# A change to a kernel

A Trainium2 kernel in raw Bass for eight cores. Each change is traced through the code before it is run; then its result is given, and at the end why.

## The inputs

From the reference program:

~~~python
D_MODEL = 1024
BATCH = 8
SEQ = 2048
DEPTH = 2
HEAD_DIM = 64
CONV_CH = D_MODEL // 4
LRU_WIDTH = D_MODEL // 4
LRU_HEADS = LRU_WIDTH // HEAD_DIM
ATT_WIDTH = D_MODEL // 2
ATT_HEADS = ATT_WIDTH // HEAD_DIM
D_MIX = CONV_CH + LRU_WIDTH + ATT_WIDTH
D_IN_PROJ = 2 * CONV_CH + 2 * LRU_WIDTH + 3 * ATT_WIDTH
IN_SPLITS = (CONV_CH, 2 * CONV_CH, 2 * CONV_CH + LRU_WIDTH, 2 * CONV_CH + 2 * LRU_WIDTH,
             2 * CONV_CH + 2 * LRU_WIDTH + ATT_WIDTH, 2 * CONV_CH + 2 * LRU_WIDTH + 2 * ATT_WIDTH)
CONV_KERNEL = 31
LRU_CONV_KERNEL = 4
LRU_C = 8.0
DILATED_PATTERNS = ((128, 1), (512, 4), (2048, 16))
ROPE_THETA = 10000.0
N_MEM = 256
MEM_HEADS = 4
MEM_HEAD_DIM = D_MODEL // MEM_HEADS
D_FF = 2816
FFN_CONV_KERNEL = 3
EPS = 1e-6
def setup_inputs(seed: int = 0) -> dict:
    key = jax.random.key(seed)
    ks = iter(jax.random.split(key, 40))
    L = DEPTH
    f32 = jnp.float32
    def nrm(shape, fan_in):
        return jax.random.normal(next(ks), shape, f32) * (fan_in ** -0.5)
    def gain(shape):
        return 1.0 + 0.05 * jax.random.normal(next(ks), shape, f32)
    def bias(shape):
        return 0.02 * jax.random.normal(next(ks), shape, f32)
    x = jax.random.normal(next(ks), (BATCH, SEQ, D_MODEL), f32)
    mem = jax.random.normal(next(ks), (BATCH, N_MEM, D_MODEL), f32)
    u = jax.random.uniform(next(ks), (L, LRU_WIDTH), f32, 0.9, 0.999)
    a0 = u ** (1.0 / LRU_C)
    lru_lambda = jnp.log(a0) - jnp.log1p(-a0)
    blk = LRU_WIDTH // LRU_HEADS
    return {
        "x": x,
        "mem": mem,
        "g_mix_pre": gain((L, D_MODEL)),
        "w_in": nrm((L, D_MODEL, D_IN_PROJ), D_MODEL),
        "conv_w": nrm((L, CONV_KERNEL, CONV_CH), CONV_KERNEL),
        "conv_b": bias((L, CONV_CH)),
        "conv_ln_g": gain((L, CONV_CH)),
        "conv_ln_b": bias((L, CONV_CH)),
        "lru_conv_w": nrm((L, LRU_CONV_KERNEL, LRU_WIDTH), LRU_CONV_KERNEL),
        "lru_conv_b": bias((L, LRU_WIDTH)),
        "lru_w_a": nrm((L, LRU_HEADS, blk, blk), blk),
        "lru_b_a": bias((L, LRU_WIDTH)),
        "lru_w_i": nrm((L, LRU_HEADS, blk, blk), blk),
        "lru_b_i": bias((L, LRU_WIDTH)),
        "lru_lambda": lru_lambda,
        "w_out": nrm((L, D_MIX, D_MODEL), D_MIX),
        "g_mix_post": gain((L, D_MODEL)),
        "g_mem_pre": gain((L, D_MODEL)),
        "g_mem_kv": gain((L, D_MODEL)),
        "w_mem_q": nrm((L, D_MODEL, D_MODEL), D_MODEL),
        "w_mem_kv": nrm((L, D_MODEL, 2 * D_MODEL), D_MODEL),
        "w_mem_o": nrm((L, D_MODEL, D_MODEL), D_MODEL),
        "g_mem_post": gain((L, D_MODEL)),
        "g_ffn_pre": gain((L, D_MODEL)),
        "w_up": nrm((L, D_MODEL, 2 * D_FF), D_MODEL),
        "ffn_conv_w": nrm((L, FFN_CONV_KERNEL, 2 * D_FF), FFN_CONV_KERNEL),
        "ffn_conv_b": bias((L, 2 * D_FF)),
        "w_down": nrm((L, D_FF, D_MODEL), D_FF),
        "g_ffn_post": gain((L, D_MODEL)),
    }
~~~

## The kernel

This version passes the check below. Parts that the changes do not touch are left out, as marked.

~~~python
import contextlib
import numpy as np
import concourse.bass as bass
import concourse.mybir as mybir
from concourse.bass_utils import run_bass_kernel_spmd
F32 = mybir.dt.float32
BF16 = mybir.dt.bfloat16
AF = mybir.ActivationFunctionType
ALU = mybir.AluOpType
S = 2048
D = 1024
NL = 2
TB = 512
NTB = 4
NMEM = 256
DFF = 2816
NGC = 22
HT = 1024
# ... lines 19 to 24 left out
               ("conv_ln_b", 2), ("lru_conv_w", 8), ("lru_conv_b", 2), ("lru_b_a", 2), ("lru_b_i", 2),
               ("lru_lambda", 2), ("ffn_conv_w", 132), ("ffn_conv_b", 44)]:
    PC[_n] = _o
    _o += _w
NPAR = -(-_o // 8) * 8
W_IN_EXT = 2560
SEMAPHORES = ["setup_sp", "setup_pool", "masks", "xin0", "xin1", "xin2", "xin3", "xin4", "sqv", "xst0", "xst1", "xre0", "xre1", "consts", "full", "sq", "rs", "h", "x",
# ... lines 32 to 38 stand in the diff
    return slice(h * HT, (h + 1) * HT)
class Book:
    def __init__(self, handles, past):
        self.handles, self.past = handles, past
        self.count = {s: 0 for s in handles}
        self.spot = {}
        self.seen = {}
        self.bank_of, self.in_bank, self.next_bank, self.held = {}, {}, 0, {}
        self.rings, self.slot_of = {}, {}
    def hit(self, sem, *events, by=1):
        self.count[sem] += by
        for e in events:
            self.spot[e] = (sem, self.count[sem])
        return self.handles[sem], by
    def due(self, engine, *events):
        args = []
        for e in events:
            if self.past is None:
                continue
            sem, value = self.past.spot[e]
            if self.seen.get((engine, sem), 0) < value:
                self.seen[(engine, sem)] = value
                args.append((self.handles[sem], value))
        return args
    def open_tile(self, tile, banks=1, hold=False, at=None):
        b = self.next_bank if at is None else at
        while at is None and b % banks or any(b + i in self.held for i in range(banks)):
            b = (b + 1) % 8
        self.next_bank = (b + banks) % 8
        emptied = []
        for i in range(b, b + banks):
            if i in self.in_bank and ("emptied", self.in_bank[i]) not in emptied:
                emptied.append(("emptied", self.in_bank[i]))
            self.in_bank[i] = tile
            if hold:
                self.held[i] = tile
        self.bank_of[tile] = b
        return b, emptied
    def close_tile(self, tile):
        self.held = {b: t for b, t in self.held.items() if t != tile}
    def bank(self, tile):
        return self.bank_of[tile] if self.past is None else self.past.bank_of[tile]
# ... lines 81 to 88 left out
class Weave:
    def __init__(self):
        self.sides = []
    def add(self, side, delay=0, every=1):
        one = [side, delay, every]
        self.sides.append(one)
        return one
# ... lines 96 to 98 left out
    def tick(self):
        for one in list(self.sides):
            if one[1] > 0:
                one[1] -= 1
            else:
                one[1] = one[2] - 1
                self.step(one)
    def finish(self, *some):
        for one in (some or list(self.sides)):
            while one in self.sides:
                self.step(one)
class Weights:
    def __init__(self):
        self.order = []
        for l in range(NL):
# ... lines 114 to 120 stand in the diff
        self.asked = 0
    def slot(self, w):
        return self.index[w] % 4
def program(nc, bk, wts, dr, sb, psum):
    ps = [psum[:, b * TB:(b + 1) * TB] for b in range(8)]
    XH, HH, PAR, MSK, MEAN, IDENT, CST = (sb[n] for n in ("XH", "HH", "PAR", "MSK", "MEAN", "IDENT", "CST"))
    SQY, SQX, RS, WS = (sb[n] for n in ("SQY", "SQX", "RS", "WS"))
# ... lines 128 to 131 left out
    MT, MN, KM, VM, AM, BM, PM, DN, WK, WQ, WO = (sb[n] for n in ("MT", "MN", "KM", "VM", "AM", "BM", "PM", "DN", "WK", "WQ", "WO"))
# ... lines 133 to 142 left out
    def mixed(kc):
        return CA[:, kc, :] if kc < 2 else (BG[:, kc - 2, :] if kc < 4 else QT[:, kc - 4, :])
    def yt(h, c):
        return YFH[h][:, c, :] if c < 4 else YFX[0][:, c - 4, :]
    def pe_stat_y(pe, nm):
        tile = ("norm", nm)
        b, emptied = bk.open_tile(tile, 2, hold=True)
        for c in range(8):
            for w in bk.due("pe", ("consts",), ("sq", nm, c), *(emptied if c == 0 else [])):
                pe.wait_ge(*w)
            for tq in range(2):
                mm = pe.matmul(ps[b + tq], MEAN, SQY[:, bk.slot("sqy", (nm, c)), tbs(tq)], start=c == 0, stop=c == 7)
            mm.then_inc(*bk.hit("full", ("sq_used", nm, c), *([("full", tile)] if c == 7 else [])))
            yield
        bk.close_tile(tile)
    def pe_stat_x(pe, nm):
        tile = ("norm", nm)
        b, emptied = bk.open_tile(tile, 2, hold=True)
# ... lines 161 to 165 left out
                    *bk.hit("full", ("sq_used", nm, c, tq), *([("full", tile)] if c == 7 and tq == 1 else [])))
            yield
        bk.close_tile(tile)
    def act_root(act, nm, width=HT):
        tile = ("norm", nm)
        b = bk.bank(tile)
# ... lines 172 to 222 left out
    def dve_post(dve, nm, src):
# ... lines 224 to 231 left out
        for c in range(8):
# ... lines 233 to 236 left out
            dve.tensor_tensor(out=XH[h][:, c, :], in0=XH[h][:, c, :], in1=src(h, c), op=ALU.add).then_inc(
# ... lines 238 to 243 left out
        b, emptied = bk.open_tile(tile)
        s = wts.slot(w)
        for kc in range(8):
# ... lines 247 to 249 left out
        mm.then_inc(*bk.hit("full", ("full", tile), *([("w_used", w)] if used else [])))
    def pe_half(pe, tile, w, rhs, events):
        b, emptied = bk.open_tile(tile, 2)
# ... lines 253 to 258 left out
        mm.then_inc(*bk.hit("full", ("full", tile), ("w_used", w)))
# ... lines 260 to 266 left out
    def pool_feed(pool, last):
        while wts.asked <= min(last, len(wts.order) - 1):
            n = wts.asked
            w = wts.order[n]
            for x in bk.due("pool", *([("w_used", wts.order[n - 4])] if n >= 4 else [])):
                pool.wait_ge(*x)
            pool.dma_start(out=WS[:, n % 4, :, :], in_=w_source(w)).then_inc(*bk.hit("ws%d" % (n % 4), ("w", w), by=16))
            wts.asked += 1
# ... lines 275 to 279 left out
        for oc in range(8):
            pe_half(pe, ("y", l, kind, h, oc), (wname, l, h, oc), lambda kc, tq: src(kc)[:, tbs(2 * h + tq)], lambda kc: [])
            weave.tick()
    def act_y(act, l, kind, h, oc, dst, before):
# ... lines 284 to 288 left out
        act.activation(out=SQY[:, slot, :], in_=pair(bk.bank(tile)), func=AF.Square).then_inc(*bk.hit("sq", ("sq", nm, oc)))
        for w in bk.due("act", *before):
            act.wait_ge(*w)
        act.copy(out=dst(h, oc), in_=pair(bk.bank(tile))).then_inc(*bk.hit("y", tile, ("emptied", tile)))
    def act_proj_out(act, weave, l, kind, h, free):
        for oc in range(8):
# ... lines 295 to 326 left out
        b, emptied = bk.open_tile(tile)
        for kc in range(8):
# ... lines 329 to 331 left out
        mm.then_inc(*bk.hit("full", ("full", tile)))
    def act_project(act, weave, l, h):
# ... lines 334 to 337 left out
        for i in range(8):
# ... lines 339 to 344 left out
            act.copy(out=VS[:, blk % 2, :, :].rearrange("p a (c d) -> p a c d", c=3)[:, :, 0:3:2, :],
                     in_=ps[bk.bank(tile)].rearrange("p (a c d) -> p a c d", a=4, c=2)).then_inc(
                *bk.hit("vs", ("v_staged", l, blk), ("emptied", tile)))
            weave.tick()
        for ch in range(2):
            for tq in range(2):
# ... lines 351 to 355 left out
                act.activation(out=SGT[:, tq, :], in_=ps[bk.bank(tile)], func=AF.Sigmoid).then_inc(
# ... lines 357 to 359 left out
    def act_b(act, l, h, ch):
        for tq in range(2):
# ... lines 362 to 365 left out
            act.copy(out=BX[:, ch, 4 + tb * TB:4 + (tb + 1) * TB], in_=ps[bk.bank(tile)]).then_inc(
                *bk.hit("bx", ("bx", l, ch, tb), ("emptied", tile)))
        for tq in range(2):
# ... lines 369 to 372 left out
            act.activation(out=BG[:, ch, tbs(tb)], in_=ps[bk.bank(tile)], func=AF.Gelu_apprx_tanh).then_inc(
# ... lines 374 to 421 left out
    def dve_rope(dve, l, h, g, tq, qk):
        tb = 2 * h + tq
        n, slot = rotation(h, g, tq, qk)
        for i, (ab, cs) in enumerate(((0, 0), (1, 1), (0, 1), (1, 0))):
# ... lines 426 to 428 left out
            dve.tensor_tensor(out=RT[:, i, :], in0=ps[bk.bank(tile)], in1=CSN[:, tq, cs, :], op=ALU.mult).then_inc(
                *bk.hit("rope", ("rope", l, h, n, i), *([("emptied", tile)] if i >= 2 else [])))
        for ab in range(2):
# ... lines 432 to 434 left out
            dve.tensor_tensor(out=STG[h][:, slot, ab, :], in0=RT[:, 2 * ab, :], in1=RT[:, 2 * ab + 1, :],
                              op=(ALU.subtract, ALU.add)[ab]).then_inc(*bk.hit("rot", ("rot", l, h, n, ab)))
    def pool_project(pool, l):
# ... lines 438 to 441 left out
        pool.dma_start(out=WV.rearrange("p k (a c) -> p k a c", a=4), in_=dr["w_in"][l, 16:20].rearrange("a p k c -> p k a c")).then_inc(
            *bk.hit("wv", ("wv", l), by=16))
        pool.dma_start(out=IDENT, in_=dr["ident"][:, 0:128]).then_inc(*bk.hit("setup_pool", ("ident", l), by=16))
        pool.dma_start(out=EYE, in_=dr["ident"][:, 128:160]).then_inc(*bk.hit("setup_pool", ("ident", l), by=16))
        for a in range(4):
            pool.dma_start(out=GW[:, a, :], in_=dr["gw"][l, a]).then_inc(*bk.hit("gw", ("gw", l), by=16))
# ... lines 448 to 451 left out
        pool.dma_start(out=MSK.rearrange("p a t -> p (a t)"), in_=dr["msk"]).then_inc(*bk.hit("masks", ("masks", l), by=16))
        pool_feed(pool, wts.index[("in", l, 1, 1)] + 4)
        pool_mix(pool, l)
    def sp_project(sp, l, h):
        for tq in range(2):
# ... lines 457 to 463 left out
            for i, name in enumerate(("cos", "sin")):
                sp.dma_start(out=CSN[:, tq, i, :], in_=dr[name][:, tbs(tb)]).then_inc(*bk.hit("csn%d" % tq, ("csn", l, tb), by=16))
        if l == 0 and h == 0:
            for w in bk.due("sp", ("w", ("in", 0, 0, 8))):
                sp.wait_ge(*w)
            for c in range(8):
                sp.dma_start(out=XH[1][:, c, :], in_=dr["xT"][c * 128:(c + 1) * 128, hts(1)]).then_inc(
# ... lines 471 to 474 left out
        for i, (g, tq) in enumerate(GROUPS):
            for qk in range(2):
# ... lines 477 to 479 left out
                for hd in range(4):
                    for ab in range(2):
                        at = 64 * (hd % 2) + 32 * ab
                        sp.dma_start(out=(QT, KT)[qk][at:at + 32, 2 * g + hd // 2, tbs(2 * h + tq)],
                                     in_=STG[h][32 * hd:32 * hd + 32, slot, ab, :]).then_inc(*bk.hit("mv%d" % slot, ("moved", l, h, n), by=16))
# ... lines 485 to 489 left out
                sp.dma_start(out=dr["vd"][:, 128 * blk:128 * blk + 128, :].rearrange("a t c -> t a c"), in_=VS[:, blk % 2, :, :]).then_inc(
                    *bk.hit("vd%d" % (blk % 2), ("v_out", l, blk), by=16))
    def sp_store_x(sp, l, h, c):
        for w in bk.due("sp", ("x", (l - 1, "ffn_post", h), c)):
            sp.wait_ge(*w)
        sp.dma_start(out=dr["xd"][h, c], in_=XH[h][:, c, :]).then_inc(*bk.hit("xst%d" % h, ("x_stored", l, h), by=16))
# ... lines 496 to 534 left out
        b, emptied = bk.open_tile(tile, 2, at=2 * (t % 2))
# ... lines 536 to 548 left out
        mm.then_inc(*bk.hit("full", ("full", tile)))
# ... lines 550 to 578 left out
        mm.then_inc(*bk.hit("full", ("pv_done", l, u), *([("full", tile)] if t in LAST else []),
                            *([("v_used", l, p, pat)] if m == 3 and i == 1 else [])))
# ... lines 581 to 609 left out
            mm.then_inc(*bk.hit("full", ("full", tile)))
    def pe_ln(pe, l, tb, kind):
        tile = (kind, l, tb)
        b, emptied = bk.open_tile(tile, at=7)
# ... lines 614 to 617 left out
        mm.then_inc(*bk.hit("full", ("full", tile)))
# ... lines 619 to 624 left out
        b, emptied = bk.open_tile(tile, at=6)
        for w in bk.due("pe", *emptied, ("gw", l), ("ub", l, it)):
            pe.wait_ge(*w)
        pe.matmul(ps[6], GW[:, 2 * a + ch, :], UB[:, tbs(tq)], start=True, stop=True).then_inc(*bk.hit("full", ("full", tile)))
# ... lines 629 to 753 left out
    def dve_mix(dve, l):
        dve_lambda(dve, l)
        for t in range(NU + 5):
# ... lines 757 to 764 left out
            if t - 4 in LAST:
# ... lines 766 to 771 left out
                ins.then_inc(*bk.hit("attn", ("attn", l, p, m)))
# ... lines 773 to 777 left out
        for at, name in ((8, "lru_b_a"), (10, "lru_b_i"), (12, "conv_ln_g"), (14, "conv_ln_b")):
# ... lines 779 to 781 left out
    def dve_beside(dve, l, t):
        for tb in range(NTB):
            k = t - PERIOD * tb
            if k == 19:
                for ch in range(2):
                    for w in bk.due("dve", ("full", ("mean", l, tb)), ("conv", l, ch, tb), ("mean_in", l, ch, tb)):
                        dve.wait_ge(*w)
                    dve.scalar_tensor_tensor(out=AC[tb % 2][:, ch, :], in0=ps[7], scalar=-D / 256.0, in1=AC[tb % 2][:, ch, :], op0=ALU.mult,
                                             op1=ALU.add).then_inc(*bk.hit("ln", ("centred", l, ch, tb), *([("emptied", ("mean", l, tb))] if ch else [])))
# ... lines 791 to 796 left out
            if k == 27:
                for ch in range(2):
                    for w in bk.due("dve", ("silu", l, ch, tb), ("scaled", l, ch, tb)):
                        dve.wait_ge(*w)
                    dve.tensor_scalar(out=AC[tb % 2][:, ch, :], in0=AC[tb % 2][:, ch, :], scalar1=par(l, "conv_ln_g", ch),
                                      scalar2=par(l, "conv_ln_b", ch), op0=ALU.mult, op1=ALU.add).then_inc(*bk.hit("ln", ("z", l, ch, tb)))
# ... lines 803 to 813 left out
    def dve_tap(dve, l, it, j):
        ch, hf = it_at(it)
        src = BX[:, ch, 1 + j + HT * hf:1 + j + HT * hf + HT]
        if j == 0:
            for w in bk.due("dve", ("bpad", l), *[("bx", l, ch, tb) for tb in range(2 * hf + 2)], *([("ub", l, it - 1), ("iu", l, it - 1)] if it else [*stored(l, 1), *moved(l, 1)])):
                dve.wait_ge(*w)
            dve.tensor_scalar(out=U, in0=src, scalar1=par(l, "lru_conv_w", 4 * ch), scalar2=par(l, "lru_conv_b", ch),
                              op0=ALU.mult, op1=ALU.add).then_inc(*bk.hit("u", ("u", l, it, 0)))
        else:
            for w in bk.due("dve", ("u", l, it, j - 1)):
                dve.wait_ge(*w)
            dve.scalar_tensor_tensor(out=U, in0=src, scalar=par(l, "lru_conv_w", 4 * ch + j), in1=U, op0=ALU.mult, op1=ALU.add).then_inc(
                *bk.hit("u", ("u", l, it, j)))
    def dve_recur(dve, l, it, n):
# ... lines 828 to 832 left out
        elif n == 1:
# ... lines 834 to 838 left out
            dve.tensor_tensor_scan(out=T1, data0=T2, data1=T3, initial=CST[:, 16:17] if hf else 0.0, op0=ALU.mult, op1=ALU.add).then_inc(
# ... lines 840 to 846 left out
    def sp_mix(sp, l):
# ... lines 848 to 851 left out
        for h in range(2):
            for w in bk.due("sp", *done[h]):
                sp.wait_ge(*w)
            for c in range(8):
                sp.dma_start(out=XH[h][:, c, :], in_=dr["xd"][h, c] if l else dr["xT"][c * 128:(c + 1) * 128, hts(h)]).then_inc(
                    *bk.hit("xre%d" % h, ("x_back", l, h), by=16))
        for w in bk.due("sp", ("attn", l, 3, 3), ("cat", l, 1, 3)):
            sp.wait_ge(*w)
        for c in range(8):
            sp.dma_start(out=MT[:, c, :], in_=dr["memT"][c * 128:(c + 1) * 128, :]).then_inc(*bk.hit("memx", ("memx", l), by=16))
    def sp_taps(sp, l, n):
        tb, ch = n // 2, n % 2
        before = [("full", ("conv", l, ch_, tb_)) for tb_, ch_ in [((n - 3) // 2, (n - 3) % 2)] if n >= 3]
        for w in bk.due("sp", ("upad", l), *[("glu", l, ch, i) for i in range(tb + 1)], ("h", l, "mix_pre", 7, 1), *stored(l, 1), *before):
            sp.wait_ge(*w)
        for c in range(4):
            for i in range(4):
                at = 2 + i + TB * tb
                wd = TB + 28 - (i == 3)
                sp.dma_start(out=X4[32 * i:32 * i + 32, n % 3, c, 0:wd], in_=UPB[32 * c:32 * c + 32, ch, at:at + wd]).then_inc(
                    *bk.hit("xf%d" % (n % 3), ("x4", l, n), by=16))
    def sp_values(sp, l, n):
        p, pat = n // 3, (2, 0, 1)[n % 3]
        slot, prev = bk.take("vr", 5, (p, pat)) if l == 0 else (bk.slot("vr", (p, pat)), [((n - 5) // 3, (2, 0, 1)[(n - 5) % 3])] if n >= 5 else [])
        before = [("v_used", l, *key) for key in prev]
# ... lines 877 to 882 left out
        src = dr["vd"][p]
# ... lines 884 to 890 left out
        sp.dma_start(out=dst.rearrange("p (m r) c -> p m r c", m=4) if pat == 1 else dst, in_=src).then_inc(
            *bk.hit("vr%d" % slot, ("v_in", l, p, pat), by=16))
    def pe_kv_stat(pe, l):
        nm = (l, "kv", 0)
        b, emptied = bk.open_tile(("norm", nm), hold=True)
        for c in range(8):
            for w in bk.due("pe", ("sq", nm, c), *(emptied if c == 0 else [])):
                pe.wait_ge(*w)
            mm = pe.matmul(ps[b][:, 0:NMEM], MEAN, SQX[:, bk.slot("sqx", (nm, c)), 0:NMEM], start=c == 0, stop=c == 7)
            mm.then_inc(*bk.hit("full", ("sq_used", nm, c), *([("full", ("norm", nm))] if c == 7 else [])))
            if c % 2:
                if c == 7:
                    bk.close_tile(("norm", nm))
                yield
# ... lines 905 to 911 stand in the diff
        tile = (name, l, i)
        b, emptied = bk.open_tile(tile)
# ... lines 914 to 920 stand in the diff
    def pe_a(pe, l, hd, d):
        tile = ("am", l, hd, d)
        b, emptied = bk.open_tile(tile, 2)
        for dd in range(4):
            for j in (2 * hd, 2 * hd + 1):
                for w in bk.due("pe", *emptied, ("w", ("mq", l, j)), ("km", l, hd)):
                    pe.wait_ge(*w)
                mm = pe.matmul(ps[b + dd // 2][:, NMEM * (dd % 2):NMEM * (dd % 2) + NMEM], w_tile(("mq", l, j))[:, 4 * d + dd, :], KM[:, j, :],
                               start=j % 2 == 0, stop=j % 2 == 1)
        mm.then_inc(*bk.hit("full", ("full", tile), *([("w_used", ("mq", l, j)) for j in (2 * hd, 2 * hd + 1)] if d else [])))
    def pe_b(pe, l, hd, kt):
        tile = ("bm", l, 2 * hd + kt)
        b, emptied = bk.open_tile(tile, 2)
        for n in range(2):
            for j in (2 * hd, 2 * hd + 1):
                for w in bk.due("pe", *emptied, ("w", ("mo", l, j)), ("vm", l, hd)):
                    pe.wait_ge(*w)
                mm = pe.matmul(ps[b + n], VM[:, j, 128 * kt:128 * kt + 128], w_tile(("mo", l, j))[:, 4 * n:4 * n + 4, :].rearrange("p a c -> p (a c)"),
                               start=j % 2 == 0, stop=j % 2 == 1)
        mm.then_inc(*bk.hit("full", ("full", tile), *([("w_used", ("mo", l, j)) for j in (2 * hd, 2 * hd + 1)] if kt else [])))
    def pe_scores_mem(pe, weave, l, h, hd):
        for kt in range(2):
            tile = ("cs", l, h, hd, kt)
            b, emptied = bk.open_tile(tile, 2)
            at = NMEM * hd + 128 * kt
            for tq in range(2):
                for dc in range(8):
                    for w in bk.due("pe", *emptied, ("am", l, hd, dc // 4), ("h", l, "mem_pre", dc, h)):
                        pe.wait_ge(*w)
                    mm = pe.matmul(ps[b + tq], AM[:, dc, at:at + 128], HH[h][:, dc, tbs(tq)], start=dc == 0, stop=dc == 7)
            mm.then_inc(*bk.hit("full", ("full", tile)))
            weave.tick()
    def pe_den_mem(pe, l, h, hd):
        tile = ("cd", l, h, hd)
        b, emptied = bk.open_tile(tile, 2)
        for kt in range(2):
            for tq in range(2):
                for w in bk.due("pe", *emptied, ("pm", l, h, hd, kt)):
                    pe.wait_ge(*w)
                mm = pe.matmul(ps[b + tq], MEAN, PM[:, 2 * hd + kt, tbs(tq)], start=kt == 0, stop=kt == 1)
        mm.then_inc(*bk.hit("full", ("full", tile)))
    def pe_s(pe, weave, l, h):
        for hd in range(4):
            pe_scores_mem(pe, weave, l, h, hd)
            if hd:
                pe_den_mem(pe, l, h, hd - 1)
    def pe_y_part(pe, l, h, oc, kcs, b, emptied):
        for tq in range(2):
            for kc in kcs:
                for w in bk.due("pe", *emptied, ("bm", l, kc), ("pn", l, h, kc // 2, kc % 2)):
                    pe.wait_ge(*w)
                mm = pe.matmul(ps[b + tq], BM[:, kc, 128 * oc:128 * oc + 128], PM[:, kc, tbs(tq)], start=kc == 0, stop=kc == 7)
# ... lines 973 to 990 stand in the diff
        nm = (l, "kv", 0)
        for c in range(8):
            slot, prev = bk.take("sqx", 4, (nm, c))
            for w in bk.due("act", ("memx", l), *[("sq_used", *key) for key in prev]):
                act.wait_ge(*w)
            act.activation(out=SQX[:, slot, 0:NMEM], in_=MT[:, c, :], func=AF.Square).then_inc(*bk.hit("sq", ("sq", nm, c)))
            if c % 2:
# ... lines 998 to 1000 left out
    def act_kv(act, l, name, i):
# ... lines 1002 to 1004 left out
        act.copy(out=(KM if name == "km" else VM)[:, 2 * i:2 * i + 2, :].rearrange("p a t -> p (a t)"), in_=ps[bk.bank(tile)]).then_inc(
            *bk.hit(name, (name, l, i), ("emptied", tile)))
    def act_a(act, l, hd, d):
        tile = ("am", l, hd, d)
        for w in bk.due("act", ("full", tile)):
            act.wait_ge(*w)
        act.copy(out=AM[:, 4 * d:4 * d + 4, NMEM * hd:NMEM * hd + NMEM], in_=pair(bk.bank(tile)).rearrange("p (a t) -> p a t", a=4)).then_inc(
            *bk.hit("am", ("am", l, hd, d), ("emptied", tile)))
    def act_b_mem(act, l, kc):
        tile = ("bm", l, kc)
        for w in bk.due("act", ("full", tile)):
            act.wait_ge(*w)
        act.copy(out=BM[:, kc, :], in_=pair(bk.bank(tile))).then_inc(*bk.hit("bm", ("bm", l, kc), ("emptied", tile)))
    def act_s(act, weave, l, h):
        for hd in range(4):
            for kt in range(2):
# ... lines 1021 to 1023 left out
                act.activation(out=PM[:, 2 * hd + kt, :], in_=pair(bk.bank(tile)), func=AF.Exp, scale=1.0 / 16.0).then_inc(
                    *bk.hit("pm", ("pm", l, h, hd, kt), ("emptied", tile)))
                weave.tick()
            if hd:
                act_den_mem(act, l, h, hd - 1)
    def act_den_mem(act, l, h, hd):
        tile = ("cd", l, h, hd)
        n = 4 * h + hd
        for w in bk.due("act", ("full", tile), *([("pn", l, (n - 2) // 4, (n - 2) % 4, 1)] if n >= 2 else [])):
            act.wait_ge(*w)
        act.activation(out=DN[:, n % 2, :], in_=pair(bk.bank(tile)), func=AF.Ln, scale=float(D)).then_inc(
            *bk.hit("den", ("den_ln", l, h, hd), ("emptied", tile)))
        for w in bk.due("act", ("den_ln", l, h, hd)):
            act.wait_ge(*w)
        act.activation(out=DN[:, n % 2, :], in_=DN[:, n % 2, :], func=AF.Exp, scale=-1.0).then_inc(*bk.hit("den", ("den", l, h, hd)))
    def dve_kv_norm(dve, l):
        nm = (l, "kv", 0)
        for c in range(8):
            for w in bk.due("dve", ("rs", nm), ("memx", l)):
                dve.wait_ge(*w)
            dve.scalar_tensor_tensor(out=MN[:, c, :], in0=MT[:, c, :], scalar=par(l, "g_mem_kv", c), in1=RS[:, bk.slot("rs", nm), 0:NMEM],
                                     op0=ALU.mult, op1=ALU.mult).then_inc(*bk.hit("memn", ("memn", l, c), *([("rs_used", nm)] if c == 7 else [])))
    def dve_share(dve, l, h, hd):
        for kt in range(2):
            for w in bk.due("dve", ("den", l, h, hd), ("pm", l, h, hd, kt)):
                dve.wait_ge(*w)
            p = PM[:, 2 * hd + kt, :]
            dve.tensor_tensor(out=p, in0=p, in1=DN[:, hd % 2, :], op=ALU.mult).then_inc(*bk.hit("pn", ("pn", l, h, hd, kt)))
    def some(side, n):
        for _ in range(n):
            next(side, None)
# ... lines 1055 to 1067 stand in the diff
                pool.wait_ge(*w)
# ... lines 1069 to 1081 stand in the diff
    HG = NGC // 2
    def conv_buf(gc, which):
        return (UU if which else GT)[:, gc % 2, :]
    def pe_up(pe, weave, l, h):
        for gc, which in UP:
            pe_half(pe, ("up", l, h, gc, which), ("up", l, h, gc, which), lambda kc, tq: HH[h][:, kc, tbs(tq)],
                    lambda kc: [("h", l, "ffn_pre", kc, h)])
            weave.tick()
    def pe_down(pe, weave, l, h):
        at = {}
        for n, (oc, part) in enumerate(DOWN):
            tile = ("y", l, "ffn_post", h, oc)
            b, emptied = at.get(oc) or bk.open_tile(tile, 2)
            at[oc] = (b, [])
# ... lines 1096 to 1102 left out
            mm.then_inc(*bk.hit("full", ("wd_used", l, n), *([("full", tile)] if part else [])))
            if part:
                weave.tick()
    def act_up(act, weave, l, h):
        for gc, which in UP:
            cc = gc + NGC * which
            tile = ("up", l, h, gc, which)
            b = bk.bank(tile)
# ... lines 1111 to 1113 left out
            if h == 0:
                act.copy(out=FIX[:, cc, 0:2], in_=psum[:, b * TB + HT - 2:b * TB + HT]).then_inc(*bk.hit("halo", ("halo", l, cc)))
            out = conv_buf(gc, which)
            if h:
                for w in bk.due("act", ("fix", l)):
# ... lines 1119 to 1122 left out
            act.activation(out=out[:, 2 * h:HT], in_=psum[:, b * TB + 2 * h:b * TB + HT], func=AF.Identity, bias=par(l, "ffn_conv_b", cc),
                           scale=par(l, "ffn_conv_w", 3 * cc + 2)).then_inc(*bk.hit("ug", ("ug", tile)))
            if which == 0 and gc:
                act_gelu(act, l, h, gc - 1)
            weave.tick()
        act_gelu(act, l, h, NGC - 1)
    def act_gelu(act, l, h, gc):
        for w in bk.due("act", ("conv", ("up", l, h, gc, 0))):
            act.wait_ge(*w)
        act.activation(out=conv_buf(gc, 0), in_=conv_buf(gc, 0), func=AF.Gelu_apprx_tanh).then_inc(*bk.hit("gelu", ("gelu", l, h, gc)))
    def act_down(act, weave, l, h):
        for oc in range(8):
            act_y(act, l, "ffn_post", h, oc, yf, yf_free(l, h, oc))
            weave.tick()
    def yf_free(l, h, c):
        if c < 4:
            return []
        return [] if h else [("y_used", l, "mem_post", 1, 7)]
    def dve_up(dve, weave, l, h):
        for gc, which in UP:
            cc = gc + NGC * which
            tile = ("up", l, h, gc, which)
            b = bk.bank(tile)
            out = conv_buf(gc, which)
            for w in bk.due("dve", ("ug", tile)):
                dve.wait_ge(*w)
            dve.scalar_tensor_tensor(out=out[:, 1:HT], in0=psum[:, b * TB:b * TB + HT - 1], scalar=par(l, "ffn_conv_w", 3 * cc + 1),
                                     in1=out[:, 1:HT], op0=ALU.mult, op1=ALU.add).then_inc(*bk.hit("tap", ("tap", tile)))
            for w in bk.due("dve", ("tap", tile)):
                dve.wait_ge(*w)
            dve.scalar_tensor_tensor(out=out[:, 2:HT], in0=psum[:, b * TB:b * TB + HT - 2], scalar=par(l, "ffn_conv_w", 3 * cc),
                                     in1=out[:, 2:HT], op0=ALU.mult, op1=ALU.add).then_inc(
                *bk.hit("tap", ("conv", tile), ("emptied", tile)))
            weave.tick()
    def dve_fix(dve, l):
# ... lines 1158 to 1160 left out
        for w in bk.due("dve", ("halo", l, 2 * NGC - 1)):
            dve.wait_ge(*w)
        dve.tensor_tensor(out=FIX[:, :, 2], in0=FIX[:, :, 1], in1=w1, op=ALU.mult)
        dve.tensor_tensor(out=FIX[:, :, 0], in0=FIX[:, :, 0], in1=w0, op=ALU.mult).then_inc(*bk.hit("fix", ("fix_a", l)))
# ... lines 1165 to 1167 left out
        dve.tensor_tensor(out=FIX[:, :, 0], in0=FIX[:, :, 0], in1=FIX[:, :, 2], op=ALU.add).then_inc(*bk.hit("fix", ("fix_b", l)))
        for w in bk.due("dve", ("fix_b", l)):
            dve.wait_ge(*w)
        for t in range(2):
            ins = dve.tensor_tensor(out=FIX[:, :, t], in0=FIX[:, :, t], in1=bias, op=ALU.add)
        ins.then_inc(*bk.hit("fix", ("fix", l)))
    def pool_wd(pool, l, n):
        oc, part = DOWN[n % len(DOWN)]
        if n == 0:
            before = [("full", ("y", l, "mem_post", 1, 7))]
# ... lines 1178 to 1181 left out
        pool.dma_start(out=WD[:, n % 3, :, :], in_=dr["w_dn"][l, oc, :, HG * part:HG * part + HG, :]).then_inc(
            *bk.hit("wd%d" % (n % 3), ("wd", l, n), by=16))
    def pool_product(pool, l, h, gc):
        before = []
        if gc == 0:
            before = [("full", ("y", l, "ffn_post", 0, 7))] if h else []
        for w in bk.due("pool", ("gelu", l, h, gc), ("conv", ("up", l, h, gc, 1)), *before):
            pool.wait_ge(*w)
        pool.tensor_tensor(out=G[:, gc, :], in0=conv_buf(gc, 0), in1=conv_buf(gc, 1), op=ALU.mult).then_inc(*bk.hit("g", ("g", l, h, gc)))
    def pool_ffn(pool, l, h):
        nd = len(DOWN)
        for gc in range(NGC):
            n = wts.index[("up", l, h, gc, 0)]
            pool_feed(pool, n + 4)
            if gc:
                pool_product(pool, l, h, gc - 1)
            pool_feed(pool, n + 5)
# ... lines 1199 to 1204 left out
    with nc.Block() as block:
        @block.tensor
        def _(pe):
            weave = Weave()
            for l in range(NL):
# ... lines 1210 to 1212 left out
                weave.add(pe_stat_y(pe, (l, "mix_post", 0)), 1)
                kv = weave.add(pe_kv_stat(pe, l), 4)
                pe_proj_out(pe, weave, l, "out", "mix_post", 0, mixed)
                weave.finish(kv)
                weave.add(pe_stat_y(pe, (l, "mix_post", 1)), 1)
                pre = weave.add(pe_stat_x(pe, (l, "mem_pre", 0)), 3)
                pe_proj_out(pe, weave, l, "out", "mix_post", 1, mixed)
                for i in range(4):
                    pe_kv(pe, l, "km", i)
                    weave.tick()
                weave.finish()
# ... lines 1224 to 1226 left out
                weave.add(pe_stat_x(pe, (l, "mem_pre", 1)), 2)
                pe_s(pe, weave, l, 0)
                for i in range(4):
                    pe_kv(pe, l, "vm", i)
                    weave.tick()
                    if i == 0:
                        pe_den_mem(pe, l, 0, 3)
                weave.finish()
                for kc in range(8):
                    pe_b(pe, l, kc // 2, kc % 2)
                weave.add(pe_stat_y(pe, (l, "mem_post", 0)), 1)
# ... lines 1238 to 1245 stand in the diff
                pe_up(pe, weave, l, 0)
                weave.finish()
                weave.add(pe_stat_y(pe, (l, "ffn_post", 0)), 1)
                pe_down(pe, weave, l, 0)
                if l + 1 < NL:
                    weave.add(pe_stat_x(pe, (l + 1, "mix_pre", 0)), 7, 4)
                pe_up(pe, weave, l, 1)
                weave.finish()
                weave.add(pe_stat_y(pe, (l, "ffn_post", 1)), 1)
                pe_down(pe, weave, l, 1)
                weave.finish()
        @block.scalar
        def _(act):
            weave = Weave()
            for l in range(NL):
# ... lines 1261 to 1263 left out
                weave.add(act_kv_norm(act, l), 3)
                act_proj_out(act, weave, l, "mix_post", 0, lambda c: [])
                weave.finish()
                act_root(act, (l, "mix_post", 0))
                weave.add(act_pre(act, (l, "mem_pre", 0)), 2)
                act_proj_out(act, weave, l, "mix_post", 1, lambda c: [("y_used", l, "mix_post", 0, c)] if c >= 4 else [])
                weave.add(act_root_side(act, (l, "mix_post", 1)))
                for i in range(4):
                    act_kv(act, l, "km", i)
                    weave.tick()
                weave.finish()
# ... lines 1275 to 1277 left out
                weave.add(act_pre(act, (l, "mem_pre", 1)), 1)
                act_s(act, weave, l, 0)
                for i in range(4):
                    act_kv(act, l, "vm", i)
                    weave.tick()
                    if i == 0:
                        act_den_mem(act, l, 0, 3)
                weave.finish()
                for kc in range(8):
                    act_b_mem(act, l, kc)
                act_proj_out(act, weave, l, "mem_post", 0, lambda c: [("y_used", l, "mix_post", 1, c)] if c >= 4 else [])
                weave.add(act_root_side(act, (l, "mem_post", 0)))
                weave.add(act_pre(act, (l, "ffn_pre", 0)), 2)
                act_s(act, weave, l, 1)
                weave.finish()
                act_den_mem(act, l, 1, 3)
                act_proj_out(act, weave, l, "mem_post", 1, lambda c: [("y_used", l, "mem_post", 0, c)] if c >= 4 else [])
                weave.finish()
                weave.add(act_root_side(act, (l, "mem_post", 1)), 1)
                weave.add(act_pre(act, (l, "ffn_pre", 1)), 5, 3)
                act_up(act, weave, l, 0)
                weave.finish()
                act_down(act, weave, l, 0)
                weave.add(act_root_side(act, (l, "ffn_post", 0)), 1)
                if l + 1 < NL:
                    weave.add(act_pre(act, (l + 1, "mix_pre", 0)), 6, 4)
                act_up(act, weave, l, 1)
                weave.finish()
# ... lines 1306 to 1308 left out
        def _(dve):
# ... lines 1310 to 1315 left out
            for l in range(NL):
# ... lines 1317 to 1320 left out
                for h in range(2):
                    run(dve_post(dve, (l, "mix_post", h), yt))
# ... lines 1323 to 1327 left out
                post, pre = dve_post(dve, (l, "mem_post", 0), yt), dve_pre(dve, (l, "ffn_pre", 0))
# ... lines 1329 to 1344 left out
                weave.finish()
# ... lines 1346 to 1356 left out
        def _(sp):
            for l in range(NL):
                sp.dma_start(out=PAR[:, l, :], in_=dr["par"][l]).then_inc(*bk.hit("setup_sp", ("par",), by=16))
            for c in range(8):
                sp.dma_start(out=XH[0][:, c, :], in_=dr["xT"][c * 128:(c + 1) * 128, hts(0)]).then_inc(
                    *bk.hit("xin%d" % (c // 2), ("x_in", 0, c // 2), by=16))
# ... lines 1363 to 1368 left out
            for h in range(2):
                for c in range(8):
                    for w in bk.due("sp", ("x", (NL - 1, "ffn_post", h), c)):
                        sp.wait_ge(*w)
                    sp.dma_start(out=dr["outT"][c * 128:(c + 1) * 128, hts(h)], in_=XH[h][:, c, :]).then_inc(*bk.hit("out", ("out",), by=16))
            sp.wait_ge(bk.handles["out"], 16 * 16)
def sbuf_map(nc):
    base = -(-nc.sbuf_base // 64) * 64
    t = {}
    def put(name, shape, dtype, offset):
        n = int(np.prod(shape[1:])) * (4 if dtype == F32 else 2)
        t[name] = nc.alloc_sbuf_tensor_at(name, shape, dtype, offset=offset)[:]
        return offset + n
# ... lines 1382 to 1425 left out
    o = put("GW", [128, 4, 128], BF16, o)
    o = put("OS", [128, 2, 2, TB], F32, o)
    o = put("R2", [128, 2, TB], F32, o)
    o = put("AC1", [128, 2, TB], F32, o)
    put("EYE", [128, 32], BF16, o)
    t["AC"] = [t["AC0"], t["AC1"]]
    put("WQ", [128, 4, 8, 128], BF16, z)
# ... lines 1433 to 1441 stand in the diff
    put("DN", [128, 2, HT], F32, o)
    put("MT", [128, 8, NMEM], F32, o)
    o = put("G", [128, NGC, HT], BF16, z)
    o = put("YFX0", [128, 4, HT], F32, o)
    o = put("WD", [128, 3, NGC // 2, 128], BF16, o)
    put("YFX1", [128, 4, HT], F32, o)
    o = put("GT", [128, 2, HT], F32, o)
# ... lines 1449 to 1452 left out
def build_once(past):
    nc = bass.Bass("TRN2", target_bir_lowering=False)
    dr = {}
    for name, shape in (("xT", [D, S]), ("memT", [D, NMEM]), ("par", [NL, 128, NPAR]), ("w_in", [NL, W_IN_EXT // 128, 128, 8, 128]),
                        ("gw", [NL, 4, 128, 128]), ("w_out", [NL, 8, 128, 8, 128]), ("w_mq", [NL, 8, 128, 8, 128]),
                        ("w_mkv", [NL, 16, 128, 8, 128]), ("w_mo", [NL, 8, 128, 8, 128]), ("w_up", [NL, 2 * NGC, 128, 8, 128]),
                        ("w_dn", [NL, 8, 128, NGC, 128]), ("cos", [128, S]), ("sin", [128, S]), ("msk", [128, 3 * TB]),
                        ("ident", [128, 160])):
        dr[name] = nc.dram_tensor(name, shape, F32, kind="ExternalInput").ap()
    dr["vd"] = nc.dram_tensor("vd", [4, S, 192], BF16).ap()
    dr["xd"] = nc.dram_tensor("xd", [2, 8, 128, HT], F32).ap()
    dr["outT"] = nc.dram_tensor("outT", [D, S], F32, kind="ExternalOutput").ap()
    with contextlib.ExitStack() as es:
# ... lines 1466 to 1468 left out
        bk = Book(handles, past)
        program(nc, bk, Weights(), dr, sb, psum)
# ... lines 1471 to 1489 left out
def _prep_shared(inp):
# ... lines 1491 to 1527 left out
    return {
        "par": par, "w_in": tile_w(w_in_ext), "gw": gw, "w_out": tile_w(f(inp["w_out"])), "w_mq": np.ascontiguousarray(f(inp["w_mem_q"]).transpose(0, 2, 1)).reshape(NL, 8, 128, 8, 128),
        "w_mkv": tile_w(f(inp["w_mem_kv"])), "w_mo": f(inp["w_mem_o"]).reshape(NL, 8, 128, 8, 128), "w_up": tile_w(f(inp["w_up"])),
# ... lines 1531 to 1547 left out
~~~

## The check

Each version is built for the chip and then run in the instruction-level simulator with its race detector on. The run must end, and the outputs must be finite and agree with the reference within bounds. A version can fail by a data race, a semaphore race, a deadlock, NaN or inf, wrong values, a read of memory that it has not written, or a refusal by the build. The simulator fills memory that was never written with NaN and refuses most reads of bytes that still belong to an earlier tile. The race detector takes semaphore waits and drains, with what follows from them, as order. Queue order serves between TensorE's matmuls and transposes, except in the row-tile case below; on another engine it does not order a compute instruction's write after an earlier compute instruction's read, whatever the distance. It also counts as data races, when nothing orders them, two engines on one PSUM bank and 32-partition quadrant, reads included; two matmuls from different row tiles of one tiling mode into one bank and quadrant; and two Pool instructions in which different Q7 cores both read or both write the same 16 partitions, the cores being counted from each operand's start partition. A wait on an engine's compute instruction covers its earlier compute instructions. Most reads of SBUF or PSUM bytes last written under another tensor's name are refused, padding included.

## Change 1, to the kernel above

~~~diff
--- before.py
+++ after.py
@@ -32,7 +32,7 @@
               "y", "ynorm", "ws0", "ws1", "ws2", "ws3", "wv", "gw", "csn0", "csn1", "ones_v", "rope", "rot", "mv0", "mv1", "mv2", "mv3", "xf0", "xf1", "xf2", "vs", "vd0", "vd1",
               "vr0", "vr1", "vr2", "vr3", "vr4", "pexp", "o_out", "rinv", "attn", "diag", "glu_s", "glu", "conv", "ln", "silu",
               "bx", "bg", "lam", "lamv", "u", "ub", "gate", "decay", "beta", "a2", "sqp", "lru", "memx", "memn", "km", "vm", "pm",
-              "den", "pn", "am", "bm", "wk0", "wk1", "wq0", "wq1", "wo", "ug", "halo", "tap", "gelu", "fix", "g", "wd0", "wd1", "wd2", "out"]
+              "den", "pn", "am", "bm", "wk0", "wk1", "wk2", "wk3", "wq0", "wq1", "wo0", "wo1", "ug", "halo", "tap", "gelu", "fix", "g", "wd0", "wd1", "wd2", "out"]
 def tbs(tb):
     return slice(tb * TB, (tb + 1) * TB)
 def hts(h):
@@ -114,7 +114,7 @@
             for h in range(2):
                 self.order += [("in", l, h, i) for i in (4, 6, 8, 9, 10, 11, 5, 7, 12, 13, 14, 15, 2, 0, 3, 1)]
             self.order += [("out", l, h, oc) for h in range(2) for oc in range(8)]
-            self.order += [("mq", l, j) for j in range(4)] + [("mo", l, j) for j in (0, 1, 2, 3, 6, 7)]
+            self.order += [("mq", l, j) for j in range(4)] + [("mo", l, j) for j in range(4)]
             for h in range(2):
                 self.order += [("up", l, h, gc, which) for gc in range(NGC) for which in range(2)]
         self.index = {w: n for n, w in enumerate(self.order)}
@@ -905,7 +905,7 @@
     def w_tile(w):
         if w[0] == "mq" and w[2] >= 4:
             return WQ[:, w[2] - 4, :, :]
-        if w[0] == "mo" and w[2] in (4, 5):
+        if w[0] == "mo" and w[2] >= 4:
             return WO[:, w[2] - 4, :, :]
         return WS[:, wts.slot(w), :, :]
     def pe_kv(pe, l, name, i):
@@ -914,7 +914,7 @@
         for o in range(2):
             oc = 2 * i + o
             for kc in range(8):
-                for w in bk.due("pe", *emptied, ("wk", l, name, oc // 4), ("memn", l, kc)):
+                for w in bk.due("pe", *emptied, ("wk", l, name, oc // 2), ("memn", l, kc)):
                     pe.wait_ge(*w)
                 mm = pe.matmul(ps[b][:, NMEM * o:NMEM * o + NMEM], WK[:, oc, kc, :], MN[:, kc, :], start=kc == 0, stop=kc == 7)
         mm.then_inc(*bk.hit("full", ("full", tile)))
@@ -973,18 +973,27 @@
         if kcs[-1] == 7:
             mm.then_inc(*bk.hit("full", ("full", ("y", l, "mem_post", h, oc))))
     def pe_y(pe, weave, l, h):
-        early = 3 if h else 0
+        if h == 0:
+            for oc in range(8):
+                pe_y_part(pe, l, h, oc, range(8), *bk.open_tile(("y", l, "mem_post", h, oc), 2))
+                weave.tick()
+            return
         at = {}
-        for kcs in ((0, 1, 2, 3), (4, 5), (6, 7)):
-            for oc in range(early):
-                if oc not in at:
-                    at[oc] = bk.open_tile(("y", l, "mem_post", h, oc), 2)
+        for oc in range(2):
+            at[oc] = bk.open_tile(("y", l, "mem_post", h, oc), 2)
+            pe_y_part(pe, l, h, oc, (0, 1, 2, 3), *at[oc])
+            if oc == 0:
+                pe_den_mem(pe, l, h, 3)
+        weave.finish()
+        at[2] = bk.open_tile(("y", l, "mem_post", h, 2), 2)
+        pe_y_part(pe, l, h, 2, (0, 1, 2, 3), *at[2])
+        weave.add(pe_stat_y(pe, (l, "mem_post", 1)), 3)
+        for kcs in ((4, 5), (6, 7)):
+            for oc in range(3):
                 pe_y_part(pe, l, h, oc, kcs, *at[oc])
                 if kcs[-1] == 7:
                     weave.tick()
-                if kcs[0] == 0 and oc == 0:
-                    pe_den_mem(pe, l, h, 3)
-        for oc in range(early, 8):
+        for oc in range(3, 8):
             pe_y_part(pe, l, h, oc, range(8), *bk.open_tile(("y", l, "mem_post", h, oc), 2))
             weave.tick()
     def act_kv_norm(act, l):
@@ -1055,13 +1064,13 @@
     def pool_wk(pool, l, name, i, *before):
         for w in bk.due("pool", *before):
             pool.wait_ge(*w)
-        oc = 4 * i + 8 * (name == "vm")
-        pool.dma_start(out=WK[:, 4 * i:4 * i + 4, :, :], in_=dr["w_mkv"][l, oc:oc + 4].rearrange("a p k c -> p a k c")).then_inc(
+        oc = 2 * i + 8 * (name == "vm")
+        pool.dma_start(out=WK[:, 2 * i:2 * i + 2, :, :], in_=dr["w_mkv"][l, oc:oc + 2].rearrange("a p k c -> p a k c")).then_inc(
             *bk.hit("wk%d" % i, ("wk", l, name, i), by=16))
     def pool_cross(pool, l):
-        pool_wk(pool, l, "km", 0, ("attn", l, 3, 3))
-        pool_feed(pool, wts.index[("out", l, 0, 5)])
-        pool_wk(pool, l, "km", 1)
+        for i in range(4):
+            pool_feed(pool, wts.index[("out", l, 0, 4)] + 2 * i)
+            pool_wk(pool, l, "km", i, ("attn", l, 3, 3))
         pool_feed(pool, wts.index[("mq", l, 2)])
         for i in range(2):
             for w in bk.due("pool", ("full", ("y", l, "mix_post", 1, 7))):
@@ -1069,13 +1078,14 @@
             pool.dma_start(out=WQ[:, 2 * i:2 * i + 2, :, :], in_=dr["w_mq"][l, 4 + 2 * i:6 + 2 * i].rearrange("a p k c -> p a k c")).then_inc(
                 *bk.hit("wq%d" % i, *[("w", ("mq", l, 4 + 2 * i + j)) for j in range(2)], by=16))
             pool_feed(pool, wts.index[("mq", l, 3)])
+        for i in range(4):
+            pool_wk(pool, l, "vm", i, ("full", ("km", l, i)))
+        pool_feed(pool, wts.index[("mo", l, 3)])
         for i in range(2):
-            pool_wk(pool, l, "vm", i, ("full", ("km", l, 3)))
-        pool_feed(pool, wts.index[("mo", l, 3)])
-        for w in bk.due("pool", ("full", ("am", l, 3, 1))):
-            pool.wait_ge(*w)
-        pool.dma_start(out=WO, in_=dr["w_mo"][l, 4:6].rearrange("a p k c -> p a k c")).then_inc(
-            *bk.hit("wo", *[("w", ("mo", l, j)) for j in (4, 5)], by=16))
+            for w in bk.due("pool", ("y_used", l, "mix_post", 1, 4 + i)):
+                pool.wait_ge(*w)
+            pool.dma_start(out=WO[:, 2 * i:2 * i + 2, :, :], in_=dr["w_mo"][l, 4 + 2 * i:6 + 2 * i].rearrange("a p k c -> p a k c")).then_inc(
+                *bk.hit("wo%d" % i, *[("w", ("mo", l, 4 + 2 * i + j)) for j in range(2)], by=16))
         pool_feed(pool, wts.index[("up", l, 0, 0, 0)] + 3)
     UP = [(gc, which) for gc in range(NGC) for which in range(2)]
     DOWN = [(0, 0), (1, 0), (0, 1), (1, 1)] + [(oc, part) for oc in range(2, 8) for part in range(2)]
@@ -1238,8 +1248,6 @@
                 pe_y(pe, weave, l, 0)
                 weave.add(pe_stat_x(pe, (l, "ffn_pre", 0)), 3)
                 pe_s(pe, weave, l, 1)
-                weave.finish()
-                weave.add(pe_stat_y(pe, (l, "mem_post", 1)), 3)
                 pe_y(pe, weave, l, 1)
                 weave.finish()
                 weave.add(pe_stat_x(pe, (l, "ffn_pre", 1)), 6, 3)
@@ -1433,9 +1441,9 @@
     o = put("PM", [128, 8, HT], BF16, z)
     o = put("AM", [128, 8, 4 * NMEM], BF16, o)
     o = put("MN", [128, 8, NMEM], BF16, o)
-    put("WO", [128, 2, 8, 128], BF16, o)
     o = put("KM", [128, 8, NMEM], BF16, o)
     o = put("VM", [128, 8, NMEM], BF16, o)
+    put("WO", [128, 4, 8, 128], BF16, o)
     o += 4 * HT * 4
     put("WK", [128, 8, 8, 128], BF16, o)
     o = put("BM", [128, 8, D], BF16, o)
~~~

### Trace

1. The hunks in the diff's order.
 - `SEMAPHORES`: adds `wk2`, `wk3`; `wo` becomes `wo0`, `wo1`.
 - `Weights.order`: `mo` tiles in the WS ring go from six (0-3, 6, 7) to four (0-3).
 - `w_tile`: `mo` 4..7 are read from `WO`.
 - `pe_kv`: waits on `wk` piece `oc // 2`.
 - `pe_y`: half 0 runs plainly; half 1 starts oc 0 and 1, then `weave.finish()`, then oc 2.
 - `pool_wk` / `pool_cross`: four WK pieces of two tiles; WO in two pieces waiting on `y_used`.
 - Tensor block: `weave.finish()` and the stat_y `add` move into `pe_y`.
 - SBUF map: `WO` has four tiles and sits after `VM`.

2. Semaphores. PE waits `("wk", l, name, oc // 2)`. Tile i has oc = 2i and 2i+1, so it waits piece i, loaded by `WK[:, 2 * i:2 * i + 2]` on `"wk%d" % i`. The `vm` load of piece i waits `("full", ("km", l, i))`, an event hit by `pe_kv`. That PE instruction follows PE's own wait on the `km` load, so two increments of one `wk` semaphore are never in flight together. `wo0` and `wo1` rise by 16 per layer, and PE's `("w", ("mo", l, j))` waits find them through `spot`. This closes.

3. WS ring. Order is mq0-3, mo0-3, up... `pool_feed` waits on `order[n - 4]`: mo j on mq j, and the first four `up` tiles on mo 0..3. All are hit by `pe_a` (d = 1) and `pe_b` (kt = 1). No remaining index names mo 6 or 7. This closes.

4. Feed order in `pool_cross`. The calls go up to out(0,4), out(0,6), out(1,0), out(1,2), each needing the tile four earlier. Pool had already fed out(0,0..3) through `index[("in", l, 1, 1)] + 4`. PE's output projection reads no `km` weight, so the alternation cannot starve it. `km` is read only after both projections, when pool has issued all four pieces. `vm` piece i waits only for `km` i. This closes.

5. WO placement. PM 16384 + AM 16384 + MN 4096 + KM 4096 + VM 4096 = 45056 bytes past z. G is 22 * 1024 * 2 = 45056, so YFX0 starts at the same byte. `WO` (8192 bytes) therefore covers YFX0 chunks 0 and 1, that is, y chunks 4 and 5; piece i is exactly chunk i.
 Can the DMA land on y values still in use? It waits `("y_used", l, "mix_post", 1, 4 + i)`, the same event that act requires before overwriting that chunk in `mem_post` 0. The line that hits it is left out.
 Can act overwrite WO before PE has read it? The scalar stream runs `act_b_mem(act, l, kc)` for all eight kc before `act_proj_out(act, weave, l, "mem_post", 0, ...)`. Each waits `("full", ("bm", l, kc))`, and the matmuls of kc 4..7, the ones that read WO, waited for WO. Ordered. The casting DMA is issued from Pool, which the Trainium skill requires for a cast.

6. Banks in `pe_y`, half 1. Does the round robin keep oc 0, 1 and 2 on different pairs while all three are unfinished? `open_tile` skips only `self.held` banks. The three y tiles are not held, and `close_tile` does not move `next_bank`. Every opening in this stretch takes two banks, so there are four pairs.
 First, when does `pe_stat_x(ffn_pre, 0)` take its pair? `pe_stat_y(mem_post, 0)` is added with delay 1 before `pe_y(0)`, which ticks eight times: one tick uses the delay, seven run c = 0..6. stat_x is then added with delay 3. In `pe_s(1)` ticks:
 - tick 1: stat_y c = 7; stat_x delay to 2.
 - tick 2: stat_y closes its tile; delay to 1.
 - tick 3: delay to 0.
 - tick 4: stat_x opens its held pair.
 Tick 4 follows scores (hd 1, kt 1). The step function is left out; `add` and `tick` show one step per tick after the delay.

7. Pairs from there. Let scores (1,1) be on pair p, indices mod 4. stat_x takes p+1, held. Later openings skip p+1:
 - den 0: p+2
 - scores (2,0): p+3; scores (2,1): p
 - den 1: p+2
 - scores (3,0): p+3; scores (3,1): p
 - den 2: p+2
 - y oc 0: p+3
 - den 3: p
 - y oc 1: p+1 still held, so p+2
 Ticks 4..8 ran stat_x c = 0..4. c = 5..7 remain for the `weave.finish()` placed after oc 1, so p+1 is indeed still held when oc 1 opens.

8. After `weave.finish()` p+1 is free, but `next_bank` points to p+3, past oc 1's pair. `at[2] = bk.open_tile(("y", l, "mem_post", h, 2), 2)` finds p+3 not held and takes it. That is oc 0's pair, so `emptied` contains `("emptied", ("y", l, "mem_post", 1, 0))`.
 Is that event already met? It is hit by the `act.copy` in `act_y` on semaphore `y`, which reads the finished tile, and act needs `("full", ("y", l, "mem_post", 1, 0))`. That is incremented only under `if kcs[-1] == 7`, in the `(6, 7)` part of oc 0. PE reaches it only after `pe_y_part(pe, l, h, 2, (0, 1, 2, 3), *at[2])`, whose first matmul waits on `*emptied`. PE waits for act, and act waits for a later PE instruction.

9. Can the wait be dropped as already seen? `due` skips only if PE has seen semaphore `y` at that value, and this is the count of a copy not yet made. In the first, past-less build `due` gives no waits; the second build emits it. A different pair for oc 2 would need an opening between oc 1 and oc 2, but `weave.finish()` only continues stat_x, whose tile is already open.
 Check against the old order: `weave.finish()` came before oc 0, so oc 0, den 3, oc 1, oc 2 took p+3, p, p+1, p+2, all distinct, and oc 3 came back to p+3 after oc 0 had finished. The same count gives a sound result there.

10. Remaining places. The stat_y added inside `pe_y` opens no tile before oc 3, since its delay of 3 is used by the three ticks of the `(6, 7)` pass; it is never reached. `pe_y(0)` opens and finishes each tile in turn, as before.

11. Weighing. The WO overlay, the WK pieces and the feeds close on the printed lines. The bank choice for oc 2 does not: it is fixed at build time, so it holds on every schedule, and it first bites in layer 0, half 1 of the memory output. No race or wrong value precedes it, because PE stops at the wait instead of overwriting. The forecast is a deadlock between PE and act.

Verdict before the run: it deadlocks (chance of passing: 5 in 100).

### Result

The version deadlocked.

~~~text
DeadlockException: Deadlock detected!
simulate(): machine quiescent with 5 timeline(s) still parked — deadlock:
  Core 0: PE waits for ACT, ACT waits for PE.
  Core 0: PE is stuck at I-4273 (EventSemaphore, just before kernel.py:972): s_y (Sem119) is 24 and must be >= 25. ACT I-14570 (TensorCopy, kernel.py:292) would add 1, but comes 2 instructions after I-14568, where ACT is stuck; 71 more instructions would add to it.
  Core 0: ACT is stuck at I-14568 (EventSemaphore, just before kernel.py:289): s_full (Sem114) is 444 and must be >= 445. PE I-4301 (Matmult, kernel.py:972) would add 1, but comes 28 instructions after I-4273, where PE is stuck; 779 more instructions would add to it.
  Core 0: PL is stuck at I-19235 (EventSemaphore, just before kernel.py:273): s_full (Sem114) is 444 and must be >= 461. PE I-4301 (Matmult, kernel.py:972) would add 1, but comes 28 instructions after I-4273, where PE is stuck; 779 more instructions would add to it.
  Core 0: SP is stuck at I-20570 (EventSemaphore, just before kernel.py:495): s_x (Sem118) is 24 and must be >= 33. DVE I-17346 (TensorTensor, kernel.py:237) would add 1, but comes 22 instructions after I-17324, where DVE is stuck; 71 more instructions would add to it.
  Core 0: DVE is stuck at I-17324 (EventSemaphore, just before kernel.py:1159): s_ug (Sem186) is 0 and must be >= 1. ACT I-14595 (Activation, kernel.py:1133) would add 1, but comes 27 instructions after I-14568, where ACT is stuck; 175 more instructions would add to it.
~~~

## Trying a fix

Step 8 found this. PE at I-4273 needs s_y 25, the copy of oc 0; ACT at I-14568 needs s_full 445, from PE's own I-4301, 28 instructions on. The unfinished tiles oc 0 and oc 1 must be held, so oc 2 takes den 3's pair.

~~~diff
--- before.py
+++ after.py
@@ -981,5 +981,5 @@
         at = {}
         for oc in range(2):
-            at[oc] = bk.open_tile(("y", l, "mem_post", h, oc), 2)
+            at[oc] = bk.open_tile(("y", l, "mem_post", h, oc), 2, hold=True)
             pe_y_part(pe, l, h, oc, (0, 1, 2, 3), *at[oc])
             if oc == 0:
@@ -993,4 +993,5 @@
                 pe_y_part(pe, l, h, oc, kcs, *at[oc])
                 if kcs[-1] == 7:
+                    bk.close_tile(("y", l, "mem_post", h, oc))
                     weave.tick()
         for oc in range(3, 8):
~~~

In step 7's numbering oc 0 holds p+3, oc 1 holds p+2, and oc 2 skips p+3 and takes p, which act empties before its output tiles. Both holds end in the (6, 7) pass. Then oc 3 takes p+1 and stat_y takes p+2, oc 1's pair. That is safe if SQY has at least two slots, which is likely. The failed run never reached layer 1, so a hidden fault there is the main risk. Chance of passing: 87 in 100.

The patched version passed the check.

The pass confirms that holding oc 0 and oc 1 cures the circular wait; it was not run on a chip. The change is kept. By the pair count, `pe_stat_y` now waits for oc 1's copy. "must be held" is too strong: `open_tile` also accepts `at`, which could name a free pair for oc 2. The forecast's SQY slot count was a guess at left-out lines. By the same count the hold on oc 0 alone already makes oc 2 skip p+3 and take p, so the circular wait does not need the hold on oc 1. Neither hold was tested alone.

## Why change 1 failed

The deciding rule, from the code: a tile may not reuse a bank whose release needs a later instruction of the waiting queue. `open_tile` skips held banks only and does not ask whether a tile is finished.

Before the change, `weave.finish()` closed the statistics tile ahead of oc 0, so the round robin alone kept the three tiles apart. A chip would hang too; the Trainium skill names unsatisfiable semaphore waits as a hang cause.

The trace in hindsight. The forecast was right, and steps 6 to 8 decided it.

Step 5 rested on a left-out line for where `y_used` is hit, and step 6 on the left-out step function; the message fits the pair count reached from the latter. Step 9 weighed only another opening as a way to a different pair; marking unfinished tiles as held supplies one as well.

The failing run does not test the `WO` overlay of step 5 for the whole program, because it stopped in layer 0. The patched version keeps the overlay, the WK pieces and the feeds unchanged and passes. The trace named no second fault, and the runs showed none.

To carry over. When a change moves the point where a PSUM tile is opened or a held one is closed while accumulation tiles are unfinished, replay the round-robin bank choice by hand, and check that each reused bank is released by something that does not need a later instruction of the waiting engine.
